# A change to a kernel

A Trainium2 kernel in Tile. Each change is traced through the code before it is run; then its result is given, and at the end why.

## The inputs

From the reference program:

~~~python
D_MODEL = 1024
BATCH = 1
SEQ = 256
DEPTH = 2
DEC_BATCH = 1
DEC_SEQ = 512
PAST_LEN = 128
M_HEADS = 4
M_QK_DIM = 256
M_V_DIM = 256
M_CHUNK = 128
M_IN = 2 * M_HEADS * M_QK_DIM + 2 * M_HEADS * M_V_DIM + 4 * M_HEADS
A_HEADS = 16
A_KV_HEADS = 4
A_GROUP = A_HEADS // A_KV_HEADS
A_HEAD_DIM = 64
WINDOW = 128
A_BLOCK = 128
A_SPAN = A_BLOCK + 2 * WINDOW
A_IN = A_HEADS * A_HEAD_DIM + 2 * A_KV_HEADS * A_HEAD_DIM
NUM_BUCKETS = 32
MAX_DISTANCE = 128
D_FF = 2816
CONV_WIDTH = 3
EPS = 1e-6
N_MIXERS = 2
N_MLSTM_LAYERS = (DEPTH + 1) // 2
N_ATTN_LAYERS = DEPTH // 2
kernel_name = 'hybrid_mlstm_swa_convffn_encoder'
_drawn_inputs = setup_inputs
def setup_inputs(seed: int = 0) -> dict:
    key = jax.random.key(seed)
    ks = jax.random.split(key, 24)
    nrm = lambda k, shape, s: jax.random.normal(k, shape, jnp.float32) * s
    d = D_MODEL
    ig_bias = nrm(ks[6], (N_MLSTM_LAYERS, 2, 1, M_HEADS), 0.1)
    f_bias = 3.0 + 3.0 * jax.random.uniform(ks[7], (N_MLSTM_LAYERS, 2, 1, M_HEADS), jnp.float32)
    b_gate = jnp.concatenate([ig_bias, f_bias], axis=2).reshape(N_MLSTM_LAYERS, 4 * M_HEADS)
    return {
        'x_prompt': nrm(ks[0], (BATCH, SEQ, d), 1.0),
        'x_sample': nrm(ks[1], (DEC_BATCH, DEC_SEQ, d), 1.0),
        'c_prompt': nrm(ks[2], (BATCH, d), 1.0),
        'c_sample': nrm(ks[3], (DEC_BATCH, d), 1.0),
        'adaln_w': nrm(ks[4], (DEPTH, d, 6 * d), 0.5 * d ** -0.5),
        'adaln_b': nrm(ks[5], (DEPTH, 6 * d), 0.02),
        'norm_g': 1.0 + nrm(ks[8], (DEPTH, 2, d), 0.05),
        'mlstm_w_in': nrm(ks[9], (N_MLSTM_LAYERS, d, M_IN), d ** -0.5),
        'mlstm_b_gate': b_gate,
        'mlstm_head_g': 1.0 + nrm(ks[10], (N_MLSTM_LAYERS, M_HEADS, M_V_DIM), 0.05),
        'mlstm_w_out': nrm(ks[11], (N_MLSTM_LAYERS, M_HEADS * M_V_DIM, d), (M_HEADS * M_V_DIM) ** -0.5),
        'attn_w_in': nrm(ks[12], (N_ATTN_LAYERS, d, A_IN), d ** -0.5),
        'attn_sink': nrm(ks[13], (N_ATTN_LAYERS, A_HEADS), 0.5),
        'attn_w_out': nrm(ks[14], (N_ATTN_LAYERS, A_HEADS * A_HEAD_DIM, d), (A_HEADS * A_HEAD_DIM) ** -0.5),
        'rel_bias': nrm(ks[15], (NUM_BUCKETS, A_HEADS), 0.5),
        'ffn_w_up': nrm(ks[16], (DEPTH, d, 2 * D_FF), d ** -0.5),
        'ffn_conv_w': nrm(ks[17], (DEPTH, CONV_WIDTH, 2 * D_FF), CONV_WIDTH ** -0.5),
        'ffn_conv_b': nrm(ks[18], (DEPTH, 2 * D_FF), 0.02),
        'ffn_w_down': nrm(ks[19], (DEPTH, D_FF, d), D_FF ** -0.5),
        'final_g': 1.0 + nrm(ks[20], (d,), 0.05),
    }
def setup_inputs(seed=0):
    import zlib
    import numpy as np
    out = dict(_drawn_inputs(seed))
    spreads = {}
    factors = {'mlstm_head_g': 6.641, 'attn_sink': 40.988, 'rel_bias': 2.807, 'ffn_conv_b': 7.192}
    for name, (base, spread) in spreads.items():
        noise = np.random.default_rng([zlib.crc32(name.encode()), seed]).standard_normal(out[name].shape)
        drawn = base * np.exp(spread * noise) if base else spread * noise
        out[name] = __import__('jax').numpy.asarray(drawn.astype(out[name].dtype))
    for name, factor in factors.items():
        out[name] = (out[name] * factor).astype(out[name].dtype)
    return out
~~~

## The kernel

This version passes the check below. Parts that the changes do not touch are left out, as marked.

~~~python
from contextlib import ExitStack, contextmanager
import numpy as np
import concourse.bacc as bacc
import concourse.bass as bass
import concourse.tile as tile
from concourse import mybir
from concourse.bass_utils import run_bass_kernel_spmd
F32 = mybir.dt.float32
R = mybir.dt.float32r
AF = mybir.ActivationFunctionType
ALU = mybir.AluOpType
P = 128
D = 1024
KC = D // P
T = 768
SEQS = ((256, 768), (0, 256))
SAMPLE, PROMPT = (256, 768, 0), (0, 256, 1)
RANGES = ((256, 512, 0), (512, 768, 0), PROMPT)
H = T // 2
HALVES = ((0, H, None), (H, T, None))
GAP = 4
TG = T + GAP
DEPTH = 2
FF = 2816
FC = FF // P
NPART = FC // 2
EPS = 1e-6
LAG = 3
GROUP = 3
AHEAD = 6
HELD = float("inf")
BIG = 1.0e30
WINDOW = 128
NG = 0
AB = NG + 32
CW = AB + 96
CB = CW + 264
HG = CB + 88
FG = HG + 8
SK = FG + 8
BG = SK + 16
CT = BG + 2
NCST = CT + 16
ID = 0
MF = ID + P
MB = MF + P
OH = MB + P
NKC = OH + 512
U_MIN = 0
U_MOUT = 16
U_AIN = 20
U_AOUT = 26
U_FFN = 30
N_UNITS = U_FFN + DEPTH * NPART * 3
PAIRED = (0, 4, 1, 5, 2, 6, 3, 7)
def col(t):
    return t + (GAP if t >= 256 else 0)
def pieces(c0, c1):
    return [(max(c0, s0), min(c1, s1), q) for q, (s0, s1) in enumerate(SEQS) if max(c0, s0) < min(c1, s1)]
class Norm:
    def __init__(self, net, xt, rng, apply, on_pe=2, last=False, adds=None):
        self.net, self.xt, self.rng, self.apply = net, xt, rng, apply
        self.adds = adds or net.nc.gpsimd
        self.n = rng[1] - rng[0]
        self.sums = []
        self.on_pe = on_pe
        self.last = last
    def x(self, c):
        return self.xt[c // 4][:, c % 4, self.rng[0] : self.rng[1]]
    def square(self, c):
        net = self.net
        sq = net.tmp([P, self.n])
        net.nc.scalar.activation(sq, self.x(c), AF.Square)
        self.sums.append(sq)
        if 2 <= len(self.sums) and self.count < KC - self.on_pe:
            acc = self.sums[0]
            self.adds.tensor_tensor(acc, acc, self.sums.pop(), ALU.add)
        self.count += 1
    count = 0
    def stages(self):
        net, nc = self.net, self.net.nc
        yield 0.0
        nb = self.n // P
        pm = net.pa()
        for b in range(nb):
            for i, sq in enumerate(self.sums):
                net.mm(pm[:, 2 * b : 2 * b + 2], sq[:, b * P : (b + 1) * P], net.inv, i == 0, i == len(self.sums) - 1)
        r = net.nt.tile([P, nb], F32, tag="nr", name=net.nm("nr"), bufs=3)
        mean = pm[:, : 2 * nb].rearrange("p (b s) -> p b s", s=2)[:, :, 0]
        if self.last:
            nc.scalar.activation(r, mean, AF.Copy, bias=EPS)
        else:
            nc.vector.tensor_scalar(r, mean, EPS, None, ALU.add)
        nc.gpsimd.tensor_tensor(r, r, net.mhalf[:, :nb], ALU.pow)
        yield 2.0
        pr = net.pa()[:, : self.n]
        for b in range(nb):
            net.mm(pr[:, b * P : (b + 1) * P], r[:, b : b + 1].to_broadcast([P, P]), net.ident, True, True)
        yield from self.apply(self.x, pr, self.rng)
    def run(self):
        for c in range(KC):
            self.square(c)
        for _ in self.stages():
            pass
class Net:
    def __init__(self, tc, ctx, io):
        self.tc, self.nc, self.io = tc, tc.nc, io
        pool = lambda n, **k: ctx.enter_context(tc.tile_pool(name=n, bufs=1, **k))
        self.cp = pool("consts")
        self.hp = pool("acts")
        self.stg = pool("stage")
        self.big = pool("big")
        self.nt = pool("normtmp")
        self.psp = pool("psum", space=bass.MemoryType.PSUM)
        self.dp = pool("scratch", space=bass.MemoryType.DRAM)
        self.turn = 0
        self.n = 0
        self.fill = iter(())
        self.pend = []
    def start(self, rng, gen):
        self.pend.append([next(gen), rng, gen])
    def tick(self, us):
        for p in list(self.pend):
            if p[0] is not HELD:
                p[0] -= us
            if p[0] <= 0:
                p[0] = next(p[2], None)
                if p[0] is None:
                    self.pend.remove(p)
    def advance(self, rng, until=None):
        for p in list(self.pend):
            while p[1] == rng and p[0] != until:
                p[0] = next(p[2], None)
                if p[0] is None:
                    self.pend.remove(p)
                if until is None:
                    break
    def take(self, rng):
        (p,) = [p for p in self.pend if p[1] == rng]
        self.pend.remove(p)
        return p[2]
    def ready(self, rng):
        for p in list(self.pend):
            if p[1][0] < rng[1] and rng[0] < p[1][1]:
                for _ in p[2]:
                    pass
                self.pend.remove(p)
    def nm(self, s):
        self.n += 1
        return f"{s}_{self.n}"
    @contextmanager
    def banks(self, fixed):
        with self.tc.tile_pool(name="ps", bufs=1, space=bass.MemoryType.PSUM) as self.pb:
            self.bank = [self.pb.tile([P, 512], F32, name=self.nm("ps")) for _ in range(4)] if fixed else None
            yield
    def ps(self):
        if self.bank is None:
            return self.pb.tile([P, 512], F32, tag="ps", name=self.nm("ps"), bufs=4)
        self.turn += 1
        return self.bank[self.turn % 4]
    def pa(self):
        return self.psp.tile([P, 512], F32, tag="pa", name=self.nm("pa"), bufs=4)
    def slab(self, shape, dt=F32):
        return self.big.tile(shape, dt, tag="slab", name=self.nm("slab"), bufs=6)
    def tmp(self, shape, dt=F32):
        return self.nt.tile(shape, dt, tag="nt", name=self.nm("nt"), bufs=8)
    def cst(self, col, n=1):
        return self.cstt[:, col : col + n]
    def mm(self, out, lhsT, rhs, start, stop):
        self.nc.tensor.matmul(out, lhsT, rhs, start=start, stop=stop)
    def fp_copy_split(self, hi, lo, src, scale=None):
        nc = self.nc
        if scale is None:
            nc.scalar.copy(hi, src)
            return nc.vector.tensor_tensor(lo, src, hi.bitcast(F32), ALU.subtract)
        else:
            nc.scalar.activation(hi, src, AF.Copy, scale=scale)
            return nc.vector.scalar_tensor_tensor(lo, src, scale, hi.bitcast(F32), ALU.mult, ALU.subtract)
    def raw(self, src):
        t = self.stg.tile([P, 1024], F32, tag="raw", name=self.nm("raw"), bufs=5)
        self.nc.sync.dma_start(t, src)
        return t
    def load(self, u, h):
        return self.raw(self.io["w"][u, :, h * 1024 : (h + 1) * 1024])
    def split(self, src):
        hi = self.stg.tile([P, 1024], R, tag="whi", name=self.nm("whi"), bufs=3)
        lo = self.stg.tile([P, 1024], R, tag="wlo", name=self.nm("wlo"), bufs=3)
        self.fp_copy_split(hi, lo, src)
        return hi, lo
    def halves(self, u):
        for h in range(2):
            yield h, self.split(self.load(u, h))
    def step(self, gen, n=1):
        for _ in range(n):
            next(gen, None)
    def gemmT(self, w, q, act=None):
        for o in self.gemmT_steps(w, q, act):
            pass
        self.tick((5.2, 2.6)[q])
        return o
    def gemmT_steps(self, w, q, act=None):
        s0, s1 = SEQS[q]
        wh, wl = (t.rearrange("p (k m) -> p k m", k=KC) for t in w)
        ps = self.ps()
        o = ps[:, : s1 - s0]
        for k in range(KC):
            if act is None:
                ah, al = self.hh[:, k, s0:s1], self.hl[:, k, s0:s1]
            else:
                ah, al = act(k, s0, s1)
            self.mm(o, wh[:, k], ah, k == 0, False)
            self.mm(o, wh[:, k], al, False, False)
            self.mm(o, wl[:, k], ah, False, k == KC - 1)
            yield o
    def window(self, items):
        bank = {}
        for rng in RANGES:
            self.ready(rng)
            c0, c1, q = rng
            s0, s1 = SEQS[q]
            for i, (w, consume) in enumerate(items):
                if (i, q) not in bank:
                    bank[i, q] = self.pa() if q else self.ps()
                wh, wl = (t.rearrange("p (k m) -> p k m", k=KC) for t in w)
                o = bank[i, q][:, c0 - s0 : c1 - s0]
                for k in range(KC):
                    ah, al = self.hh[:, k, c0:c1], self.hl[:, k, c0:c1]
                    self.mm(o, wh[:, k], ah, k == 0, False)
                    self.mm(o, wh[:, k], al, False, False)
                    self.mm(o, wl[:, k], ah, False, k == KC - 1)
                self.tick(2.6)
                if c1 == s1:
                    consume(q, bank[i, q][:, : s1 - s0])
    def gemmN(self, u, evac):
        ws = []
        for _, (hi, lo) in self.halves(u):
            ws.append((hi.rearrange("p (k m) -> p k m", k=4), lo.rearrange("p (k m) -> p k m", k=4)))
        for t in range(T // P):
            ps = self.ps()
            o = ps[:, :256]
            for k in range(KC):
                wh, wl = ws[k // 4]
                ah, al = self.hh[:, k, t * P : (t + 1) * P], self.hl[:, k, t * P : (t + 1) * P]
                self.mm(o, ah, wh[:, k % 4], k == 0, False)
                self.mm(o, al, wh[:, k % 4], False, False)
                self.mm(o, ah, wl[:, k % 4], False, k == KC - 1)
            evac(t, o)
    def setup(self):
        nc, io, cp = self.nc, self.io, self.cp
        self.cstt = cp.tile([P, NCST], F32, name="cstt")
        nc.sync.dma_start(self.cstt, io["cst"])
        self.kct = cp.tile([P, 3 * P], F32, name="kct")
        nc.sync.dma_start(self.kct[:, :P], io["kc"][:, :P])
        self.ident = self.kct[:, ID : ID + P]
        self.ones = cp.tile([P, P], F32, name="ones")
        nc.vector.memset(self.ones, 1.0)
        self.inv = cp.tile([P, 2], F32, name="inv")
        nc.vector.memset(self.inv, 1.0 / D)
        self.mhalf = cp.tile([P, 8], F32, name="mhalf")
        nc.vector.memset(self.mhalf, -0.5)
        self.silc = cp.tile([P, KC, 32], F32, name="silc")
        nc.vector.memset(self.silc, 0.0)
        nc.scalar.activation(
            self.silc[:, :, 0:2], self.cst(CT, 16).rearrange("p (k s) -> p k s", s=2), AF.Silu
        )
        self.mod = [cp.tile([P, 48, 2], F32, name=f"mod{l}") for l in range(DEPTH)]
        self.gain = [[cp.tile([P, KC, 2], F32, name=f"gain{l}{i}") for i in range(2)] for l in range(DEPTH)]
        self.zh = self.hp.tile([P, 4, 4, H], R, name="zh")
        self.zl = self.hp.tile([P, 4, 4, H], R, name="zl")
        flat = lambda z: z.rearrange("p a b c -> p (a b c)").rearrange("p (k t) -> p k t", k=KC)
        self.hh, self.hl = flat(self.zh), flat(self.zl)
    def load_x(self, src, ranges=RANGES, xt=None):
        xt = xt or [self.slab([P, 4, T]) for _ in range(2)]
        for c0, c1, _ in ranges:
            for i in range(2):
                self.nc.sync.dma_start(xt[i][:, :, c0:c1], src[:, 4 * i : 4 * i + 4, c0:c1])
        return xt
    def save_x(self, xt, dst, rng):
        c0, c1, _ = rng
        for i in range(2):
            self.nc.sync.dma_start(dst[:, 4 * i : 4 * i + 4, c0:c1], xt[i][:, :, c0:c1])
    def adaln(self, l, th):
        nc = self.nc
        hold = None
        def fetch(i):
            nonlocal hold
            k, h = divmod(i, 2)
            c0 = th * 2048 + h * 1024
            src = self.io["adaln_w"][l, k * P : (k + 1) * P, c0 : c0 + 1024]
            if k < 2:
                return self.raw(src)
            z = (i - 4) % 3
            if z == 0:
                hold = self.slab([P, 3, 1024])
            nc.sync.dma_start(hold[:, z], src)
            return hold[:, z]
        ps = self.ps()
        for i in range(2 * KC):
            k, h = divmod(i, 2)
            cur = fetch(i)
            for g in range(2):
                r0 = 32 * (2 * h + g)
                self.mm(
                    ps[r0 : r0 + 32, :], self.silc[:, k, :], cur[:, g * 512 : (g + 1) * 512], k == 0, k == KC - 1
                )
            if i < 2 * KC - 1 and h:
                yield
        sb = self.stg.tile([P, 2, 256], F32, tag="raw", name=self.nm("sb"), bufs=5)
        sb = [sb[:, z] for z in range(2)]
        nc.vector.tensor_copy(sb[0], ps[:, :256])
        nc.scalar.copy(sb[1], ps[:, 256:])
        pt = self.ps()
        for b in range(4):
            nc.tensor.transpose(
                pt[:, b * P : (b + 1) * P], sb[b // 2][:, (b % 2) * P : (b % 2 + 1) * P], self.ident
            )
        src = pt.rearrange("p (b g s) -> p g b s", b=4, g=4)[:, :, :, 0:2]
        dst = self.mod[l][:, th * 16 : (th + 1) * 16, :].rearrange("p (g b) s -> p g b s", g=4)
        ab = self.cst(AB + 48 * l + 16 * th, 16).rearrange("p (g b) -> p g b", g=4)
        for s in range(2):
            nc.vector.tensor_tensor(dst[:, :, :, s], src[:, :, :, s], ab, ALU.add)
        if th == 0:
            for s in range(2):
                nc.vector.scalar_tensor_tensor(
                    self.gain[l][0][:, :, s],
                    self.mod[l][:, 8:16, s],
                    1.0,
                    self.cst(NG + 16 * l, 8),
                    ALU.add,
                    ALU.mult,
                )
        yield
    def adaln_g(self, l, grp):
        nc = self.nc
        fetch = lambda k: self.raw(
            self.io["adaln_w"][l, k * P : (k + 1) * P, grp * 1024 : (grp + 1) * 1024]
        )
        part = [fetch(0), fetch(1)]
        yield
        ps = self.ps()
        for k in range(0, KC, 2):
            with self.tc.manual_schedule(engines={mybir.EngineType.PE}):
                for z in (1, 0):
                    for g in range(4):
                        self.mm(
                            ps[32 * g : 32 * g + 32, :256], self.silc[:, k + z, :],
                            part[z][:, g * 256 : (g + 1) * 256], k + 1 - z == 0, k + 1 - z == KC - 1,
                        )
            if k < KC - 2:
                part = [fetch(k + 2), fetch(k + 3)]
                yield
                yield
        sb = self.stg.tile([P, 2, P], F32, tag="raw", name=self.nm("sb"), bufs=5)
        nc.vector.tensor_copy(sb[:, 0], ps[:, :P])
        nc.scalar.copy(sb[:, 1], ps[:, P : 2 * P])
        pt = self.ps()[:, : 2 * P]
        for b in range(2):
            nc.tensor.transpose(pt[:, b * P : (b + 1) * P], sb[:, b], self.ident)
        src = pt.rearrange("p (b g s) -> p g b s", b=2, g=4)
        dst = self.mod[l][:, grp * 8 : (grp + 1) * 8, :].rearrange("p (g b) s -> p g b s", g=4)
        ab = self.cst(AB + 48 * l + 8 * grp, 8).rearrange("p (g b) -> p g b", g=4)
        for s in range(2):
            nc.vector.tensor_tensor(dst[:, :, :, s], src[:, :, :, s], ab, ALU.add)
        i = {1: 0, 4: 1}.get(grp)
        if i is not None:
            for s in range(2):
                nc.vector.scalar_tensor_tensor(
                    self.gain[l][i][:, :, s], self.mod[l][:, grp * 8 : (grp + 1) * 8, s], 1.0,
                    self.cst(NG + (2 * l + i) * 8, 8), ALU.add, ALU.mult,
                )
        yield
    def adaln_v(self, l, pool):
        nc = self.nc
        stt = nc.vector.scalar_tensor_tensor
        rows = [(grp, k) for grp in range(6) for k in range(KC)]
        fetch = lambda grp, k: self.raw(
            self.io["adaln_w"][l, k * P : (k + 1) * P, grp * 1024 : (grp + 1) * 1024]
        )
        raw = fetch(*rows[0])
        yield
        for grp, k in rows:
            if k == 0:
                acc = pool.tile([P, 2, 1024], F32, tag="ada", name=self.nm("ada"), bufs=1)
            row = raw
            if (grp, k) != rows[-1]:
                raw = fetch(*rows[grp * KC + k + 1])
            for s in range(2):
                w = self.silc[:, k, s : s + 1]
                if k == 0:
                    nc.vector.tensor_scalar(acc[:, s], row, w, None, ALU.mult)
                else:
                    stt(acc[:, s], row, w, acc[:, s], ALU.mult, ALU.add)
            if k < KC - 1:
                yield
                continue
            with self.tc.high_priority():
                ps = self.ps()
                for s in range(2):
                    for b in range(2):
                        r0 = 32 * (2 * s + b)
                        self.mm(ps[r0 : r0 + 32, :], self.ones[:, :32], acc[:, s, b * 512 : (b + 1) * 512], True, True)
            sb = self.stg.tile([P, 2, 256], F32, tag="raw", name=self.nm("sb"), bufs=5)
            sb = [sb[:, z] for z in range(2)]
            nc.vector.tensor_copy(sb[0], ps[:, :256])
            nc.scalar.copy(sb[1], ps[:, 256:])
            pt = self.ps()
            for t in range(4):
                nc.tensor.transpose(
                    pt[:, t * P : (t + 1) * P], sb[t // 2][:, (t % 2) * P : (t % 2 + 1) * P], self.ident
                )
            src = pt.rearrange("p (t g s) -> p g t s", t=4, g=4)[:, :, :, 0]
            ab = self.cst(AB + 48 * l + 8 * grp, 8).rearrange("p (b t) -> p b t", b=2)
            dst = self.mod[l][:, grp * 8 : (grp + 1) * 8, :].rearrange("p (b t) s -> p b t s", b=2)
            for s in range(2):
                nc.vector.tensor_tensor(dst[:, :, :, s], src[:, 2 * s : 2 * s + 2], ab, ALU.add)
            i = {1: 0, 4: 1}.get(grp)
            if i is not None:
                for s in range(2):
                    stt(
                        self.gain[l][i][:, :, s], self.mod[l][:, grp * 8 : (grp + 1) * 8, s], 1.0,
                        self.cst(NG + (2 * l + i) * 8, 8), ALU.add, ALU.mult,
                    )
            yield
    def modulated(self, l, i):
        nc = self.nc
        def apply(x, pr, rng):
            c0, c1, q = rng
            for c in range(KC):
                t = self.tmp([P, c1 - c0])
                sh = self.mod[l][:, 24 * i + c, q : q + 1]
                nc.vector.scalar_tensor_tensor(t, x(c), self.gain[l][i][:, c, q : q + 1], pr, ALU.mult, ALU.mult)
                hi, lo = self.hh[:, c, c0:c1], self.hl[:, c, c0:c1]
                nc.scalar.activation(hi, t, AF.Identity, bias=sh)
                nc.vector.scalar_tensor_tensor(lo, t, sh, hi.bitcast(F32), ALU.add, ALU.subtract)
            return ()
        return apply
    def scaled(self, x, pr, rng):
        for c in range(KC):
            self.nc.vector.tensor_tensor(x(c), x(c), pr, ALU.mult)
        return ()
    def modulate(self, xt, rng, l, i):
        c0, c1, q = rng
        for c in range(KC):
            x = xt[c // 4][:, c % 4, c0:c1]
            self.nc.vector.tensor_scalar(
                x, x, self.gain[l][i][:, c, q : q + 1], self.mod[l][:, 24 * i + c, q : q + 1], ALU.mult, ALU.add
            )
            self.fp_copy_split(self.hh[:, c, c0:c1], self.hl[:, c, c0:c1], x)
    def output(self, x, pr, rng):
        nc = self.nc
        side = self.tmp([P, rng[1] - rng[0]])
        nc.scalar.copy(side, pr)
        for c in range(KC):
            if c in (2, 5, 7):
                nc.scalar.activation(x(c), x(c), AF.Copy, scale=self.cst(FG + c))
                nc.gpsimd.tensor_tensor(x(c), x(c), side, ALU.mult)
            else:
                nc.vector.scalar_tensor_tensor(x(c), x(c), self.cst(FG + c), pr, ALU.mult, ALU.mult)
            self.nc.sync.dma_start(self.io["y"][:, c, rng[0] : rng[1]], x(c))
            if c % 2:
                yield 1.3
    def resid(self, xt, o, l, gc, c, rng):
        c0, c1, q = rng
        x = xt[c // 4][:, c % 4, c0:c1]
        self.nc.vector.scalar_tensor_tensor(x, o, self.mod[l][:, gc + c, q : q + 1], x, ALU.mult, ALU.add)
    def out_proj(self, u0, act, xt, l, apply):
        def tiles():
            kept = []
            for u in range(4):
                for h, w in self.halves(u0 + u):
                    kept.append(w)
                    yield 0, 2 * u + h, w
            for c in (5, 6, 7):
                yield 1, c, kept[c]
            yield 1, 4, self.split(self.load(u0 + 2, 0))
            for u in range(2):
                for h, w in self.halves(u0 + u):
                    yield 1, 2 * u + h, w
        norms = [Norm(self, xt, half, apply, last=True, adds=self.nc.vector) for half in HALVES]
        self.turn = 1
        for i, (z, c, w) in enumerate(tiles()):
# ... lines 482 to 492 left out
    def product(self, o, w, act, c0, c1):
        wh, wl = (t.rearrange("p (k m) -> p k m", k=KC) for t in w)
        for k in range(KC):
            if act is None:
                ah, al = self.hh[:, k, c0:c1], self.hl[:, k, c0:c1]
            else:
                ah, al = act(k, c0, c1)
            self.mm(o, wh[:, k], ah, k == 0, False)
            self.mm(o, wh[:, k], al, False, False)
            self.mm(o, wl[:, k], ah, False, k == KC - 1)
    def mlstm(self, pool, gw, xt):
        nc, io = self.nc, self.io
        T6 = T // P
        G = 36
        A = self.slab([P, 4, T])
        B = self.slab([P, 4, T])
# ... lines 509 to 511 left out
        def gates(q, o):
            s0, s1 = SEQS[q]
            nc.scalar.activation(gi[:, s0:s1], o[0:G], AF.Identity, bias=self.cstt[0:G, BG : BG + 1])
            nc.scalar.activation(gf[:, s0:s1], o[64 : 64 + G], AF.Identity, bias=self.cstt[0:G, BG + 1 : BG + 2])
        def keep(t, i, c):
            def evac(q, o):
                s0, s1 = SEQS[q]
                self.fp_copy_split(t[:, 0, c, s0:s1], t[:, 1, c, s0:s1], o, (1.0 / 16.0, None)[i])
            return evac
        qt0 = self.slab([P, 2, 2, T], R)
        ws = [(gw, gates)] + [(w, keep(qt0, 0, c)) for c, w in self.halves(U_MIN)]
        self.load_x(io["x"], RANGES[2:], xt)
        nc.sync.dma_start(self.kct[:, P:], io["kc"][:, P : 3 * P])
# ... lines 525 to 545 left out
        md = self.dp.tile([G, T], F32, name="mrows")
        nc.sync.dma_start(md, M)
        aT = pool.tile([P, T6, G], F32, name="aT")
        eT = pool.tile([P, T6, G], F32, name="eT")
        def columns(src, dst):
            pt = self.pa()[:, : T6 * G]
            for t in range(T6):
                nc.tensor.transpose(pt[:, t * G : (t + 1) * G], src[:, t * P : (t + 1) * P], self.ident[0:G, 0:G])
            nc.vector.tensor_copy(dst, pt.rearrange("p (t g) -> p t g", g=G))
        hsT = [self.slab([P, 4, T]) for _ in range(2)]
        for h in range(4):
# ... lines 557 to 560 left out
                mask = self.kct[:, (MF, MB)[d] : (MF, MB)[d] + P]
                nc.gpsimd.tensor_tensor(
                    mb[:, 2 + d].rearrange("p (t c) -> p t c", t=T6),
                    mb[:, d].rearrange("p (t c) -> p t c", t=T6),
                    mask.unsqueeze(1).to_broadcast([P, T6, P]),
                    ALU.add,
                )
            qk = []
            for i in range(2):
                if h == 0 and i == 0:
                    qk.append(qt0)
                    continue
                t = self.slab([P, 2, 2, T], R)
                for c, w in self.halves(U_MIN + 3 * h + i):
                    for q in range(2):
                        keep(t, i, c)(q, self.gemmT(w, q))
                        if h and (q <= c or h > 1):
                            self.step(self.fill)
                    if h:
                        self.step(self.fillp)
                qk.append(t)
            qt, kt = qk
            def values():
                v = self.slab([P, 2, T6, 258], R)
                nc.vector.memset(v[:, 0, :, 256:258].bitcast(F32), 1.0)
                nc.vector.memset(v[:, 1, :, 256:258].bitcast(F32), 0.0)
                def evac(t, o):
                    self.fp_copy_split(v[:, 0, t, :256], v[:, 1, t, :256], o)
                    if t % 2 == 0:
                        self.step(self.fill)
                    elif h:
                        self.step(self.fillp)
                self.gemmN(U_MIN + 3 * h + 2, evac)
                return v
            if h == 0:
                v = values()
                columns(a, aT)
            pts = {}
            for q, (s0, s1) in enumerate(SEQS):
                n = (s1 - s0) // P
                for j in range(n):
                    kj = s0 // P + j
                    ks = slice(kj * P, (kj + 1) * P)
                    S = self.pa()[:, : s1 - s0]
                    for c in range(2):
                        self.mm(S, kt[:, 0, c, ks], qt[:, 0, c, s0:s1], c == 0, False)
                        self.mm(S, kt[:, 0, c, ks], qt[:, 1, c, s0:s1], False, False)
                        self.mm(S, kt[:, 1, c, ks], qt[:, 0, c, s0:s1], False, c == 1)
                    w = (n + 1) * P
                    nb = (j + 1) * P
                    E = pool.tile([P, 640], F32, tag="E", name=self.nm("E"), bufs=2)
                    ab = aT[:, kj, 32 + h : 33 + h]
                    af = aT[:, kj, h : h + 1]
                    act = nc.scalar.activation
                    if j:
                        act(E[:, : j * P], mb[:, 1, s0 : s0 + j * P], AF.Exp, bias=ab, scale=-1.0)
                    act(E[:, j * P : nb], mb[:, 3, ks], AF.Exp, bias=ab, scale=-1.0)
                    act(E[:, nb : nb + P], mb[:, 2, ks], AF.Exp, bias=af, scale=-1.0)
                    if j < n - 1:
                        act(E[:, nb + P : w], mb[:, 0, (kj + 1) * P : s1], AF.Exp, bias=af, scale=-1.0)
                    nc.vector.tensor_tensor(E[:, :nb], S[:, :nb], E[:, :nb], ALU.mult)
                    nc.vector.tensor_tensor(E[:, nb:w], S[:, j * P :], E[:, nb:w], ALU.mult)
                    if q == 0:
                        t = [pool.tile([P, 640], R, tag="PT", name=self.nm("PT"), bufs=8) for _ in range(2)]
                        self.fp_copy_split(t[0][:, :w], t[1][:, :w], E[:, :w])
                        pts[q, j, 0] = [x[:, nb:w] for x in t]
                        pts[q, j, 1] = [x[:, :nb] for x in t]
                    else:
                        for d, cols in ((0, slice(nb, w)), (1, slice(0, nb))):
                            m = cols.stop - cols.start
                            pts[q, j, d] = [self.tmp([P, m], R) for _ in range(2)]
                            self.fp_copy_split(*pts[q, j, d], E[:, cols])
            if h:
                v = values()
            if h == 0:
                nc.vector.tensor_tensor(F, F, M, ALU.add)
                nc.scalar.activation(F, F, AF.Exp, scale=-1.0)
                columns(F, eT)
            ss = pool.tile([P, T6], F32, tag="ss", name=self.nm("ss"), bufs=2)
            for q, (s0, s1) in enumerate(SEQS):
                n = (s1 - s0) // P
                self.step(self.fillp, 2)
                hq = []
                for i in range(n):
                    ti = s0 // P + i
                    hs = pool.tile([P, 256], F32, tag="hs", name=self.nm("hs"), bufs=4)
                    hq.append(hs)
                    dn = pool.tile([P, 2], F32, tag="dn", name=self.nm("dn"), bufs=4)
                    out = []
                    for d in range(2):
                        o = self.pa()[:, :258]
                        js = range(0, i + 1) if d == 0 else range(i, n)
                        for j in js:
                            ph, pl = pts[q, j, d]
                            c0 = (i - j) * P if d == 0 else i * P
                            tj = s0 // P + j
                            self.mm(o, ph[:, c0 : c0 + P], v[:, 0, tj], j == js[0], False)
                            self.mm(o, ph[:, c0 : c0 + P], v[:, 1, tj], False, False)
                            self.mm(o, pl[:, c0 : c0 + P], v[:, 0, tj], False, j == js[-1])
                        nc.scalar.activation(dn[:, d : d + 1], o[:, 256:257], AF.Abs)
                        out.append(o)
                    em = eT[:, ti, h:36:32]
                    nc.vector.tensor_tensor(dn, dn, em, ALU.max)
                    nc.vector.reciprocal(dn, dn)
                    nc.scalar.activation(hs, out[0][:, :256], AF.Copy, scale=dn[:, 0:1])
                    nc.vector.scalar_tensor_tensor(hs, out[1][:, :256], dn[:, 1:2], hs, ALU.mult, ALU.add)
                    sq = pool.tile([P, 256], F32, tag="sq", name=self.nm("sq"), bufs=1)
                    nc.scalar.activation(sq, hs, AF.Square, accum_out=ss[:, ti : ti + 1])
                t0, t1 = s0 // P, s1 // P
                nc.vector.tensor_scalar(ss[:, t0:t1], ss[:, t0:t1], 1.0 / 256.0, EPS, ALU.mult, ALU.add)
                nc.gpsimd.tensor_tensor(ss[:, t0:t1], ss[:, t0:t1], self.mhalf[:, : t1 - t0], ALU.pow)
                for ti in range(t0, t1):
                    hs = hq[ti - t0]
                    nc.scalar.activation(hs, hs, AF.Copy, scale=ss[:, ti : ti + 1])
                for c in range(2):
                    pt = self.pa()
                    for ti in range(t0, t1):
                        nc.tensor.transpose(
                            pt[:, (ti - t0) * P : (ti - t0 + 1) * P], hq[ti - t0][:, c * P : (c + 1) * P], self.ident
                        )
                    ch = 2 * h + c
                    nc.vector.tensor_scalar(
                        hsT[ch // 4][:, ch % 4, s0:s1], pt[:, : s1 - s0], self.cst(HG + ch), None, ALU.mult
                    )
        ho = [self.slab([P, 2, 2, T], R) for _ in range(4)]
        for u in range(4):
            for c, w in self.halves(U_MIN + 12 + u):
                ch = 2 * u + c
                for q, (s0, s1) in enumerate(SEQS):
                    o = self.gemmT(w, q)
                    self.step(self.fill)
                    sg = pool.tile([P, s1 - s0], F32, tag="E", name=self.nm("sg"), bufs=2)
                    nc.scalar.activation(sg, o, AF.Sigmoid)
                    nc.gpsimd.tensor_tensor(sg, sg, hsT[ch // 4][:, ch % 4, s0:s1], ALU.mult)
                    self.fp_copy_split(ho[u][:, 0, c, s0:s1], ho[u][:, 1, c, s0:s1], sg)
        return lambda k, s0, s1: (ho[k // 2][:, 0, k % 2, s0:s1], ho[k // 2][:, 1, k % 2, s0:s1])
    def swa(self, pool):
        nc, io = self.nc, self.io
        oh = pool.tile([33, 512], F32, tag="t", name="oh", bufs=4)
        nc.sync.dma_start(oh, io["kc"][0:33, OH : OH + 512])
        rb = pool.tile([33, 16], F32, name="rb")
        nc.vector.memset(rb[32:33], 1.0)
        nc.sync.dma_start(rb[0:32], io["rel_bias"])
        def halves2(o, hh, ll, p0):
            src = o[p0 : p0 + 64]
            for b in (p0, 64 - p0):
                nc.scalar.copy(hh[b : b + 64], src)
            for b in (p0, 64 - p0):
                nc.vector.tensor_tensor(ll[b : b + 64], src, hh[p0 : p0 + 64].bitcast(F32), ALU.subtract)
        kk = [self.slab([P, 2, 2, T], R) for _ in range(2)]
        def keys(c):
            def evac(q, o):
                s0, s1 = SEQS[q]
                for e in range(2):
                    halves2(o, kk[c][:, e, 0, s0:s1], kk[c][:, e, 1, s0:s1], 64 * e)
            return evac
        qts = [None] * 4
# ... lines 718 to 721 left out
            def evac(q, o):
                s0, s1 = SEQS[q]
                for e in range(2):
                    src = o[64 * e : 64 * e + 64]
                    hi = qt[64 * e : 64 * e + 64, 2 * c + e, s0:s1]
                    lo = qt[64 - 64 * e : 128 - 64 * e, 2 * c + e, s0:s1]
                    nc.scalar.activation(hi, src, AF.Copy, scale=0.125)
                    nc.vector.scalar_tensor_tensor(lo, src, 0.125, hi.bitcast(F32), ALU.mult, ALU.subtract)
# ... lines 730 to 736 left out
        bs = pool.tile([16, 512], F32, tag="t", name="bs", bufs=4)
        nc.scalar.copy(bs, pb)
        bd = self.dp.tile([16, 512], F32, name="brow")
        nc.sync.dma_start(bd, bs)
        v = pool.tile([P, T // P, 256], F32, name="vn")
        self.gemmN(U_AIN + 1, lambda t, o: nc.scalar.copy(v[:, t], o))
        att = [self.slab([P, 4, T]) for _ in range(2)]
        def weights():
            yield next(rest)[1]
            for u in range(1, 4):
                for _, w in self.halves(U_AIN + 2 + u):
                    yield w
        def project():
            ws = weights()
            nxt = next(ws)
            for j in range(1, 8):
                w, nxt = nxt, next(ws, None)
                evac = queries(j // 2, j % 2)
                for q in range(2):
                    for o in self.gemmT_steps(w, q):
                        yield
                    evac(q, o)
        def pack(c):
            for s0, s1 in SEQS:
                self.fp_copy_split(self.hh[:, c, s0:s1], self.hl[:, c, s0:s1], att[c // 4][:, c % 4, s0:s1])
# ... lines 762 to 776 left out
        def scores(b):
            j, kv = b.j, b.j // 2
            if j not in bias:
                bias[j] = []
                for e in range(2):
                    bt = pool.tile([P, 384], F32, tag="bt", name=self.nm("bt"), bufs=3)
# ... lines 783 to 790 left out
            K = b.K
            b.t = t = pool.tile([P, 2, 384], F32, tag="t", name=self.nm("t"), bufs=4)
            st = pool.tile([P, 8], F32, tag="st", name=self.nm("st"), bufs=6)
            rm, mx, sm, rd = (st[:, 2 * z : 2 * z + 2] for z in range(4))
            for e in range(2):
                S = self.pa()[:, :K]
# ... lines 797 to 816 left out
        def flip(b):
            b.pt = pool.tile([P, 2, 384], F32, tag="pt", name=self.nm("pt"), bufs=5)
            for e in range(2):
                pp = self.pa()[:, : b.K]
                for kb in range(b.nk):
                    ks = slice(kb * P, (kb + 1) * P)
                    nc.tensor.transpose(pp[:, ks], b.t[:, e, ks], self.ident)
                if e:
                    nc.vector.tensor_copy(b.pt[:, e, : b.K], pp)
                else:
                    nc.scalar.copy(b.pt[:, e, : b.K], pp)
# ... lines 828 to 864 left out
    def quarter(self, i):
        y = lambda z: z.rearrange("p j k t -> p (j k) t")
        if i < 2:
            return [[y(z)[:, 4 * i + k] for k in range(4)] for z in (self.yh, self.yl)]
        if i < 6:
            return [[y(z)[:, 4 * i - 8 + k] for k in range(4)] for z in (self.zh, self.zl)]
        return self.b22
    def combined(self, l, i, pool):
        nc = self.nc
        one = lambda dt: pool.tile([P, H], dt, tag="bq", name=self.nm("bq"), bufs=8)
        full = {}
        def put(j, k, src):
            hi, lo = self.quarter(j)
            return self.fp_copy_split(hi[k], lo[k], src)
        def modulate(b, c, x, pr, rng):
            c0, c1, _ = rng
            for p0, p1, q in pieces(c0, c1):
                s = slice(p0 - c0, p1 - c0)
                sh = self.mod[l][:, 24 * i + c, q : q + 1]
                nc.vector.scalar_tensor_tensor(
                    b[:, s], x(c)[:, s], self.gain[l][i][:, c, q : q + 1], pr[:, s], ALU.mult, ALU.mult
                )
                nc.scalar.activation(b[:, s], b[:, s], AF.Identity, bias=sh)
        def apply(x, pr, rng):
# ... lines 889 to 898 left out
            dsh = pool.tile([P, 4], F32, name="dsh")
# ... lines 900 to 902 left out
            def scale(c):
                stt(held[:, c], x(c), self.gain[l][i][:, c, q : q + 1], pr, ALU.mult, ALU.mult)
            late = []
            def put_late(j, k, src):
                hi, lo = self.quarter(j)
                nc.scalar.copy(hi[k], src)
                flush()
                late.append((lo[k], src, hi[k].bitcast(F32)))
            def flush():
                while late:
                    nc.vector.tensor_tensor(*late.pop(), ALU.subtract)
            for k in range(4):
                scale(k)
# ... lines 916 to 959 left out
    def evict(self, r, o):
        for p0, p1, _ in pieces(0, H):
            self.nc.scalar.copy(r[:, col(p0) : col(p0) + p1 - p0], o[:, p0:p1])
    def outset(self, o, w, r1):
        part = lambda i: [t[:, 512 * i : 512 * (i + 1)] for t in w]
        self.quarters(o, part(0), self.B11, True)
        self.nc.scalar.copy(r1[:, col(H) :], o)
        yield
        self.quarters(o, part(1), self.B21, False)
        self.evict(r1, o)
    def pair(self, pool, u, bank, rows, rest=False, behind=None):
        nc = self.nc
        r1, r2 = rows
        rb, ra = (self.load(u, h) for h in (1, 0))
        q = [t[:, 512 * i : 512 * (i + 1)] for t in (ra, rb) for i in range(2)]
        tt = nc.gpsimd.tensor_tensor
        tt(q[2], q[2], q[3], ALU.add)
        if not rest:
            wa = self.split(ra)
        tt(q[0], q[2], q[0], ALU.subtract)
        tt(q[1], q[1], q[0], ALU.subtract)
        s1h, s1l = (pool.tile([P, 512], R, tag=t, name=self.nm(t), bufs=1) for t in ("s1h", "s1l"))
# ... lines 982 to 987 left out
        tt(q[2], q[3], q[0], ALU.subtract)
        wc = self.split(ra)
        wb = self.split(rb)
        e, b = bank(1), bank(2)
        nc.scalar.copy(b, fork)
        p5 = self.tmp([P, H])
        def fifth():
            self.quarters(e, (s1h, s1l), self.T1, True)
            nc.scalar.copy(p5, e)
# ... lines 997 to 1009 left out
        self.quarters(d, part(wb, 0), self.T3, False)
        u3 = self.tmp([P, H])
        nc.scalar.copy(u3, d)
        self.quarters(b, part(wc, 1), self.B22, False)
# ... lines 1014 to 1017 left out
    def prepare(self, u0, l):
# ... lines 1019 to 1023 left out
        if l:
            spare = self.slab([P, 3072], R)
            wa = [spare[:, 1024 * (z + 1) : 1024 * (z + 2)] for z in range(2)]
        self.fp_copy_split(*wa, self.load(u0 + 1, 0))
        for i in range(0 if l else 2):
            self.fp_copy_split(*ahead[i], self.load(u0 + 3 + i, 0))
        return wa, ahead, spare
    def head(self, u0, last_tile, pool, urows, mark, early):
        nc = self.nc
        part = lambda w, i: [t[:, 512 * i : 512 * (i + 1)] for t in w]
        wa2, ahead, spare = early
        done = spare is None
        spare = spare or self.slab([P, 3072], R)
        s1 = [
            [pool.tile([P, 512], R, tag=t, name=self.nm(t), bufs=1) for t in ("s1h", "s1l")],
# ... lines 1039 to 1041 left out
        ra, rb = [None] * 2, [None] * 2
        ra[0], rb[0] = (self.load(u0, h) for h in range(2))
        ra[1], rb[1] = (self.load(u0 + 1, h) for h in range(2))
        ah = [None if done else self.load(u0 + 3 + i, 0) for i in range(2)]
        q = [[t[:, 512 * i : 512 * (i + 1)] for t in ab for i in range(2)] for ab in zip(ra, rb)]
        wa, wc, wb = [None, wa2], [None] * 2, [None] * 2
# ... lines 1048 to 1051 left out
        def sums(i):
            tt = nc.vector.tensor_tensor
            s2, s4, s1_, a22 = q[i]
            tt(s1_, s1_, a22, ALU.add)
            nc.scalar.copy(s1[i][0], s1_)
            tt(s2, s1_, s2, ALU.subtract)
            tt(s4, s4, s2, ALU.subtract)
            tt(s1[i][1], s1_, s1[i][0].bitcast(F32), ALU.subtract)
            tt(s1_, a22, s2, ALU.subtract)
        def split(src, to=None):
            hi, lo = to or (self.stg.tile([P, 1024], R, tag=t, name=self.nm(t), bufs=3) for t in ("whi", "wlo"))
            nc.scalar.copy(hi, src)
            return (hi, lo), lambda: nc.vector.tensor_tensor(lo, src, hi.bitcast(F32), ALU.subtract)
        tt = nc.vector.tensor_tensor
        p5, u3 = ([self.tmp([P, H]) for _ in range(2)] for _ in range(2))
        wa[0] = self.split(ra[0])
        sums(0)
        wc[0] = self.split(ra[0])
        for _ in last_tile:
            pass
# ... lines 1072 to 1078 left out
        sums(1)
        wc[1] = self.split(ra[1])
        next(first, None)
        step()
# ... lines 1083 to 1111 left out
        nc.scalar.copy(p5[1], banks[1][0])
        wb[0], low = split(rb[0])
        (e, b, d), (e2, b2, d2) = banks
        (r1, r2), (r3, r4) = rows
# ... lines 1116 to 1125 left out
        step(2)
        wb[1], low = split(rb[1])
        step(3)
        self.quarters(b2, part(wc[1], 1), self.B22, False)
# ... lines 1130 to 1142 left out
    def ffn(self, l, xt, pool, last_tile, apply, keep=None):
        nc = self.nc
        u0 = U_FFN + l * NPART * 3
        early = self.prepare(u0, l)
        next(last_tile)
        urows = [self.slab([P, 4, TG]) for _ in range(2)]
# ... lines 1149 to 1151 left out
        def conv(u, y, ch):
            cb = self.cst(CB + l * 44 + ch)
            w = lambda tap: self.cst(CW + (l * 44 + ch) * 3 + tap)
            nc.scalar.activation(y, u, AF.Identity, bias=cb, scale=w(1))
            stt = nc.vector.scalar_tensor_tensor
            stt(y[:, 1:], u[:, :-1], w(0), y[:, 1:], ALU.mult, ALU.add)
            stt(y[:, :-1], u[:, 1:], w(2), y[:, :-1], ALU.mult, ALU.add)
        held = []
        def silu(yrow):
            for j in range(2):
                nc.scalar.activation(yrow[:, j], yrow[:, j], AF.Silu)
        def product(yrow, g):
            for j in range(2):
                y = yrow[:, 2 + j]
                nc.gpsimd.tensor_tensor(y, y, yrow[:, j], ALU.mult)
                self.fp_copy_split(g[:, 0, j], g[:, 1, j], y)
        def up(p):
            urow = urows[0] if p == 0 else urows[1]
            fixed = lambda i: self.bank[i][:, :H]
            if p == 0:
                eng = mybir.EngineType
                self.ready(HALVES[0])
                with self.tc.manual_schedule(engines={eng.PE, eng.Activation, eng.DVE}):
                    behind[:] = self.head(u0, last_tile, pool, urows, mark, early)
            yrow = self.slab([P, 4, TG])
            g = self.slab([P, 2, 2, TG], R)
            for i in range(2):
                if p:
                    rows = [urow[:, 2 * i + j] for j in range(2)]
                    with ExitStack() as order:
# ... lines 1182 to 1184 left out
                        bank = lambda j: self.pa()[:, :H] if j == 1 and other else fixed(j)
                        self.pair(pool, u0 + 3 * p + i, bank, rows, p == 1, held.pop() if held else None)
                for j in range(2):
                    conv(urow[:, 2 * i + j], yrow[:, 2 * i + j], i * FC + 2 * p + j)
# ... lines 1189 to 1192 left out
            else:
                gate = held.pop()
                held.append(lambda: (gate(), product(yrow, g)))
            return g
        def mark(t):
            hi, _ = self.quarter(self.B11)
            self.mm(t, hi[0][:, :P], hi[0], True, True)
        def down(p, g):
            ws = (w for _, w in self.halves(u0 + 3 * p + 2))
            chunk = lambda w, i: [t[:, 512 * i : 512 * (i + 1)] for t in w]
            def tile(w, c, rng):
                s0, s1, _ = rng
                o = self.pa()[:, : s1 - s0]
                cs = slice(c % 4 * P, (c % 4 + 1) * P)
                for i in range(2):
                    wh, wl = chunk(w, i)
                    gh, gl = (g[:, z, i, col(s0) : col(s0) + s1 - s0] for z in range(2))
                    self.mm(o, wh[:, cs], gh, i == 0, False)
                    self.mm(o, wh[:, cs], gl, False, False)
                    self.mm(o, wl[:, cs], gh, False, i == 1)
                self.resid(xt, o, l, 40, c, rng)
# ... lines 1214 to 1220 left out
            for rng in RANGES:
                norm = Norm(self, xt, rng, apply, last=keep is None and rng is RANGES[-1], adds=None if keep is not None else nc.vector)
                for c in range(KC):
                    tile(ws[c // 4], c, rng)
                    norm.square(c)
                    if keep is not None or rng is not RANGES[-1] or c < 3:
                        self.tick(0.65)
                if keep is not None:
# ... lines 1229 to 1237 left out
    def run(self):
        tc = self.tc
        self.setup()
        with self.banks(False), tc.tile_pool(name="mlstm", bufs=1) as pool:
            act = self.first(pool)
        xs = self.dp.tile([P, KC, T], F32, name="xs")
        for l in range(DEPTH):
            if l == 1:
                with self.banks(False), tc.tile_pool(name="swa", bufs=1) as pool:
                    act = self.swa(pool)
            with self.banks(True), tc.tile_pool(name="ffn", bufs=1) as pool:
                self.yh = pool.tile([P, 2, 4, H], R, name="yh")
                self.yl = pool.tile([P, 2, 4, H], R, name="yl")
# ... lines 1251 to 1257 left out
    def first(self, pool):
        x = self.io["x"]
        xt = self.load_x(x, RANGES[:1])
        ada = self.adaln(0, 0)
# ... lines 1262 to 1266 left out
        Norm(self, xt, RANGES[1], self.scaled).run()
        self.graw = self.raw(self.io["wg"])
        steps(2)
        gates = self.split(self.graw)
        for rng in RANGES[:2]:
            self.modulate(xt, rng, 0, 0)
        def chain(*gens):
            for g in gens:
                yield from g
# ... lines 1276 to 1278 left out
        for _ in chain(self.fillp, self.fill):
            pass
        return act
def _colpack(a):
    a = a.reshape(a.shape[:-1] + (-1, P))
    return np.moveaxis(a, -1, 0).reshape(P, -1)
def _unit_T(w):
    return w.reshape(KC, P, 2, P).transpose(1, 2, 0, 3).reshape(P, 2048)
def _unit_N(w):
    return w.reshape(KC, P, 256).transpose(1, 0, 2).reshape(P, 2048)
def _unit_D(w):
    return w.reshape(2, P, 2, 512).transpose(1, 2, 0, 3).reshape(P, 2048)
def _buckets():
    out = np.zeros(511, np.int64)
    edges = [8, 12, 16, 23, 32, 46, 64, 91]
    for i in range(511):
        rel = i - 255
        n = abs(rel)
        b = n if n < 8 else 7 + sum(n >= e for e in edges)
        out[i] = b + (16 if rel > 0 else 0)
    return out
def _shape_constants():
    kc = np.zeros((P, NKC), np.float32)
    kc[:, ID : ID + P] = np.eye(P, dtype=np.float32)
    s = np.arange(P)[:, None]
    t = np.arange(P)[None, :]
    kc[:, MF : MF + P] = np.where(s > t, BIG, 0.0)
    kc[:, MB : MB + P] = np.where(s < t, BIG, 0.0)
    b = _buckets()
    kc[b, OH + 510 - np.arange(511)] = 1.0
    rel = 255 - np.arange(511)
    kc[32, OH : OH + 511] = np.where(np.abs(rel) > WINDOW, -BIG, 0.0)
    return kc
def _pack(inp):
# ... lines 1313 to 1334 left out
    for h in range(4):
        for i in range(3):
            f = _unit_N if i == 2 else _unit_T
            w[U_MIN + 3 * h + i] = f(wi[:, i * D + h * 256 : i * D + (h + 1) * 256])
        w[U_MIN + 12 + h] = _unit_T(wi[:, 3 * D + h * 256 : 3 * D + (h + 1) * 256])
    wg = np.zeros((D, P), np.float32)
    gates = wi[:, 4 * D :].reshape(D, 2, 2, 4)
# ... lines 1342 to 1363 left out
def build(arr):
    from contextlib import ExitStack
    nc = bacc.Bacc("TRN2", target_bir_lowering=False, num_devices=1, dynamic_dma_scratch_size=1024)
    io = {
        n: nc.dram_tensor(f"in_{n}_dram", a.shape, mybir.dt.from_np(a.dtype), kind="ExternalInput").ap()
        for n, a in arr.items()
    }
    io["y"] = nc.dram_tensor("out_0_dram", (P, KC, T), F32, kind="ExternalOutput").ap()
    with tile.TileContext(nc, schedule_with_timeline_sim=True) as tc, ExitStack() as ctx:
        Net(tc, ctx, io).run()
    return nc
def kernel(**inputs):
    arr = _pack({n: np.asarray(a) for n, a in inputs.items()})
    nc = build(arr)
    r = run_bass_kernel_spmd(nc, [{f"in_{n}_dram": a for n, a in arr.items()}], core_ids=[0])
    y = r.results[0]["out_0_dram"].transpose(1, 0, 2).reshape(D, T).T
    return (
        np.ascontiguousarray(y[0:256]).reshape(1, 256, D),
        np.ascontiguousarray(y[256:768]).reshape(1, 512, D),
    )
~~~

## The check

Each version is built for the chip and then run in the instruction-level simulator with its race detector on. The run must end, and the outputs must be finite and agree with the reference within bounds. A version can fail by a data race, a semaphore race, a deadlock, NaN or inf, wrong values, a read of memory that it has not written, or a refusal by the build. The simulator fills memory that was never written with NaN and refuses most reads of bytes that still belong to an earlier tile. Tile gives a tile its slot at its first write; tiles of one tag take their slots in the order in which the code first writes them, while other ready work may be reordered; a deadlock over slots is found when the kernel is built. The race detector takes semaphore waits and drains, with what follows from them, as order. Queue order serves between TensorE's matmuls and transposes, except in the row-tile case below; on another engine it does not order a compute instruction's write after an earlier compute instruction's read, whatever the distance. It also counts as data races, when nothing orders them, two engines on one PSUM bank and 32-partition quadrant, reads included; two matmuls from different row tiles of one tiling mode into one bank and quadrant; and two Pool instructions in which different Q7 cores both read or both write the same 16 partitions, the cores being counted from each operand's start partition. A wait on an engine's compute instruction covers its earlier compute instructions. Most reads of SBUF or PSUM bytes last written under another tensor's name are refused, padding included.

## Change 1, to the kernel above

~~~diff
--- before.py
+++ after.py
@@ -350,7 +350,7 @@
                 part = [fetch(k + 2), fetch(k + 3)]
                 yield
                 yield
-        sb = self.stg.tile([P, 2, P], F32, tag="raw", name=self.nm("sb"), bufs=5)
+        sb = self.tmp([P, 2, P])
         nc.vector.tensor_copy(sb[:, 0], ps[:, :P])
         nc.scalar.copy(sb[:, 1], ps[:, P : 2 * P])
         pt = self.ps()[:, : 2 * P]
@@ -399,8 +399,7 @@
                     for b in range(2):
                         r0 = 32 * (2 * s + b)
                         self.mm(ps[r0 : r0 + 32, :], self.ones[:, :32], acc[:, s, b * 512 : (b + 1) * 512], True, True)
-            sb = self.stg.tile([P, 2, 256], F32, tag="raw", name=self.nm("sb"), bufs=5)
-            sb = [sb[:, z] for z in range(2)]
+            sb = [self.tmp([P, 256]) for _ in range(2)]
             nc.vector.tensor_copy(sb[0], ps[:, :256])
             nc.scalar.copy(sb[1], ps[:, 256:])
             pt = self.ps()
~~~

### Trace

1. The hunks, in order.
 - Hunk 1, `adaln_g`: `sb`, `[P, 2, P]` F32 (1024 B a partition), leaves `stg` tag "raw" (5 slots) for `self.tmp`, that is `nt` tag "nt" (8 slots). Its writers are a VectorE and a ScalarE copy; its readers are two TensorE transposes.
 - Hunk 2, `adaln_v`: one `[P, 2, 256]` "raw" tile becomes two `[P, 256]` "nt" tiles (1024 B each), with the same two copies and four transposes.

2. Space and shapes. Tag "nt" already holds `[P, H]`, 384 × 4 = 1536 B, so 1024 B tiles add nothing to the slot size. `sb[:, 0]` is `[P, 128]`, and `sb[t // 2][:, ...]` still indexes a list of two `[P, 256]` tiles. Each half is fully written before its transposes, so no unwritten byte is read.

3. Engines. The copies read one PSUM operand and write SBUF, as before. The order of copies and transposes is tracked by Tile per tile. The operands stay legal.

4. Who else holds "nt" slots while the generators run? In `mlstm`, q = 1: `pts[q, j, d] = [self.tmp([P, m], R) for _ in range(2)]`. SEQS[1] = (0, 256), so n = 2: j = 0 gives d = 0 and d = 1, two tiles each (4); j = 1 gives 4 more. That is 8 tiles, every slot of the tag. Their last readers are the `self.mm(o, ph[...], ...)` and `pl` matmuls of q = 1, in the later `ss` loop.

5. Can a new `sb` be written between those writes and those reads? For h > 0, `if h: v = values()` stands exactly there, and its `evac` calls `self.step(self.fill)` at even t and `self.step(self.fillp)` at odd t. The assignments of `fill` and `fillp` are in left-out lines of `first`; the printed `adaln_v(self, l, pool)` and `adaln_g` are generators shaped for them.

6. Count `fill` steps, taken as `adaln_v` not stepped earlier. Step 1 reaches the first yield, and step n handles row n − 2. Groups end at rows 7, 15, 23, 31, 39, 47, hence at steps 9, 17, 25, 33, 41, 49.
 - h = 0: `values()` gives steps 1–3, ahead of `pts`.
 - h = 1: `q <= c` gives 3 for qt (4–6) and 3 for kt (7–9); values 10–12.
 - h = 2: 13–16, 17–20, values 21–23.
 - h = 3: 24–27, 28–31, values 32, 33, 34 at t = 0, 2, 4.
 - The `ho` loop gives 35–50. The total of 50 fits the 49 needed, which supports the assumption.
 So step 33, the end of group 3, falls at t = 2 inside `values()` of h = 3, with all eight "nt" slots held.

7. Does that only delay, or does it close a cycle? `sb[0]` is the ninth "nt" tile and needs a slot whose q = 1 matmuls have finished. Under `banks(False)`, `self.ps()` is tag "ps" with 4 slots, first written in code order. After `sb` the code takes `pt = self.ps()`, written by transposes that read `sb`. The bank for t = 3 of `gemmN` comes after `pt` in that tag, so it cannot be written first.

8. Do the q = 1 matmuls need t = 3? They read `v[:, 0, tj]` with tj = 0, 1 only. Their outputs, however, are `self.pa()` tiles, tag "pa", 4 slots, written after those of q = 0. The q = 0 products, with s0 // P = 2, read tj = 2..5, and d = 1 at i = 0 takes all four. They therefore need t = 3, 4 and 5. The circle is: `sb` → q = 1 matmuls → q = 0 outputs on "pa" → `v` at t = 3 → "ps" order → `pt` → `sb`. `high_priority` covers only the reducing matmuls and frees no slot.

9. `fillp`, if a chain of `adaln_g` with 8 yields a group: h = 0 gives 4 steps and h = 1, 2, 3 give 11 each. Step 32 then falls at t = 3 of `values()` in h = 3, the same circle through hunk 1. Step 24 falls before the q = 0 products of h = 2; by then `v` is complete, so that one only waits.

10. Before the change `sb` sat on "raw", whose tiles are read by short filler or split work, independent of `pts`. Nothing found points to a race or wrong values. The slot circle stands on every schedule given the tag order, and a build-time slot deadlock precedes any run. The remaining doubt is the unseen placing of the generators. The forecast is a deadlock while the kernel is built.

Verdict before the run: it deadlocks (chance of passing: 9 in 100).

### Result

The version deadlocked.

~~~text
DeadlockException: Deadlock detected!
Tile nt_516_3611 (needed by I-3613, InstTensorCopy from kernel.py::403) is waiting for a slot of tag 'nt' of pool 'normtmp' (bufs=8); all of that tag's slots are held by nt_493_3473, nt_494_3474, nt_495_3477, nt_496_3478, nt_499_3494, nt_500_3495, nt_501_3498, nt_502_3499.
Tile whi_575_3988 (needed by I-3990, InstTensorCopy from kernel.py::174) is waiting for a slot of tag 'whi' of pool 'stage' (bufs=3); all of that tag's slots are held by whi_505_3507, whi_508_3513, whi_566_3914.
Tile raw_606_4227 (needed by I-4228, InstDMACopy from kernel.py::181) is waiting for a slot of tag 'raw' of pool 'stage' (bufs=5); all of that tag's slots are held by raw_574_3986, raw_583_4060, raw_592_4134, raw_596_4165, raw_604_4218.
Tile ada_603_4217 (needed by I-4220, InstTensorScalarPtr from kernel.py::390) is waiting for a slot of tag 'ada' of pool 'mlstm' (bufs=1); all of that tag's slots are held by ada_523_3695.
If the tiles on a line above must be live at the same time, raise bufs= for their tag or give some of them another tag.
  line 1376, in kernel: nc = build(arr)
  line 1371, in build: with tile.TileContext(nc, schedule_with_timeline_sim=True) as tc, ExitStack() as ctx:
~~~

## Trying a fix

Steps 4 to 8 found it: nt_516_3611 is `sb` in `adaln_v`, and nt_493_3473 to nt_502_3499 are the eight `pts` tiles. Step 9's `adaln_g` tile shares the slip. Tag "E" supplies both with non-"raw" slots never live across a generator step, without new space.

~~~diff
--- before.py
+++ after.py
@@ -351,5 +351,5 @@
                 yield
                 yield
-        sb = self.tmp([P, 2, P])
+        sb = self.work.tile([P, 2, P], F32, tag="E", name=self.nm("sb"), bufs=2)
         nc.vector.tensor_copy(sb[:, 0], ps[:, :P])
         nc.scalar.copy(sb[:, 1], ps[:, P : 2 * P])
@@ -400,5 +400,6 @@
                         r0 = 32 * (2 * s + b)
                         self.mm(ps[r0 : r0 + 32, :], self.ones[:, :32], acc[:, s, b * 512 : (b + 1) * 512], True, True)
-            sb = [self.tmp([P, 256]) for _ in range(2)]
+            sb = pool.tile([P, 2, 256], F32, tag="E", name=self.nm("sb"), bufs=2)
+            sb = [sb[:, z] for z in range(2)]
             nc.vector.tensor_copy(sb[0], ps[:, :256])
             nc.scalar.copy(sb[1], ps[:, 256:])
@@ -1256,4 +1257,5 @@
             self.ready(rng)
     def first(self, pool):
+        self.work = pool
         x = self.io["x"]
         xt = self.load_x(x, RANGES[:1])
~~~

Every printed step of `fill` and `fillp` stands where no "E" tile has a reader still to come, and each `sb` is read within its own step, so slot waits point only backward. At 2048 B and 1024 B both fit the 2560 B slot. The remaining risks are a left-out use of "E", or a generator that outlives pool "mlstm", though `first` drains both chains. These weigh little against a pass. Chance of passing: 88 in 100.

The patched version passed the check.

The run confirms that the nt circle is gone; the patched version was not run on a chip. The patch cures the fault and keeps both `sb` tiles off "raw". It gives up the "nt" tag: `sb` now shares two "E" slots with the `E` and `sg` tiles, whose next writes may wait for the transposes. No run tested the `adaln_g` hunk alone; its `self.work` pool rests on left-out call lines.

## Why change 1 failed

The rule comes from the message and the check: a tile waits while all slots of its tag are held, and tiles of one tag are first written in code order. Such a wait closes a circle when the holders' readers need work that tag order puts behind the waiter, or behind a tile made from it, as the bank for t = 3 stands behind `pt`. Before the change, "raw" protected `sb`, because its slots do not wait for `pts`.

On a chip. The build stops while the instructions are being ordered, so no program exists and nothing reaches a chip.

The trace in hindsight. The forecast was right, and steps 4 to 8 decided it.

Steps 5, 6 and 9 rested on the unseen assignments of `fill` and `fillp`. The name counters make step 6 likely: with the slab as 503, banks 510 and 512 serve t = 0 and 1, 513 serves t = 2, and 514 to 518 are row, bank, two `sb` tiles and `pt`. The even spacing raw_574, 583, 592 fits the `ho` loop, hence h = 3.

Step 9's second circle, through `adaln_g`, is not named by the message and was not run alone. The patched version lacks it, since that `sb` is on "E".

To carry over. When a short-lived tile of an interleaved generator moves to another tag, check whether all slots of that tag are held at a point where the generator is stepped, and whether the holders' readers need work that cannot go before the moved tile, because tag order puts it behind that tile or behind a tile made from it. If they need no work that cannot go before the moved tile, whatever puts it behind, the moved tile only waits.
